# A change to a kernel

A Trainium2 kernel in Tile. Each change is traced through the code before it is run; then its result is given, and at the end why.

## The inputs

From the reference program:

~~~python
D_MODEL = 1024
BATCH = 1
SEQ = 256
DEPTH = 2
HEAD_DIM = 64
ROPE_DIM = HEAD_DIM // 4
ROPE_THETA = 500000.0
NORM_EPS = 1e-6
Q_BLOCK = 128
SCALE = HEAD_DIM ** -0.5
NEG = -1e30
FORCE = 1e9
NSA_HEADS = 5
CMP_BLOCK = 32
CMP_STRIDE = 16
CMP_HIDDEN = 128
SLC_BLOCK = 64
SLC_TOPN = 16
WIN = 512
DSA_HEADS = 5
IDX_HEADS = 8
IDX_DIM = 32
IDX_ROPE_DIM = IDX_DIM // 4
DSA_TOPK_MAX = 256
DIL_PAIRS = ((128, 1), (512, 4), (2048, 16))
DIL_HEADS_PER_GROUP = 2
DIL_HEADS = len(DIL_PAIRS) * DIL_HEADS_PER_GROUP
DIL_KEYS = DIL_PAIRS[0][0] // DIL_PAIRS[0][1] + 1
D_MIX = (NSA_HEADS + DSA_HEADS + DIL_HEADS) * HEAD_DIM
D_FF = 2816
CONV_WIDTH = 3
IN_SPLITS = (
    NSA_HEADS * HEAD_DIM,
    HEAD_DIM, HEAD_DIM,
    HEAD_DIM, HEAD_DIM,
    HEAD_DIM, HEAD_DIM,
    3 * NSA_HEADS,
    DSA_HEADS * HEAD_DIM, HEAD_DIM, HEAD_DIM,
    IDX_HEADS * IDX_DIM, IDX_DIM, IDX_HEADS,
    DIL_HEADS * HEAD_DIM, DIL_HEADS * HEAD_DIM, DIL_HEADS * HEAD_DIM,
)
GDN_CHUNK = 64
def setup_inputs(seed=0):
    out = dict(first_inputs(seed))
    for name, value in second_inputs(seed + 1).items():
        if name != "x":
            out[name + "_2"] = value
    return out
def setup_inputs(seed=0):
    import zlib
    import numpy as np
    out = dict(_drawn_inputs(seed))
    spreads = {}
    factors = {'cmp_pos': 6.229,
     'norm2_g': 3.509,
     'conv_b': 4.936,
     'final_g': 5.023,
     'ada_b_2': 3.641,
     'gdn_norm_2': 26.247,
     'mlstm_i_bias_2': 64.0,
     'mlstm_norm_2': 8.0}
    for name, (base, spread) in spreads.items():
        noise = np.random.default_rng([zlib.crc32(name.encode()), seed]).standard_normal(out[name].shape)
        drawn = base * np.exp(spread * noise) if base else spread * noise
        out[name] = __import__('jax').numpy.asarray(drawn.astype(out[name].dtype))
    for name, factor in factors.items():
        out[name] = (out[name] * factor).astype(out[name].dtype)
    return out
~~~

## The kernel

This version passes the check below. Parts that the changes do not touch are left out, as marked.

~~~python
import math
from contextlib import ExitStack
import ml_dtypes
import numpy as np
import concourse.bass as bass
import concourse.tile as tile
from concourse import mybir
from concourse._compat import with_exitstack
F32 = mybir.dt.float32
F32R = mybir.dt.float32r
BF16 = mybir.dt.bfloat16
AF = mybir.ActivationFunctionType
ALU = mybir.AluOpType
AX = mybir.AxisListType
PSUM = bass.MemoryType.PSUM
P = 128
T = 256
# ... lines 18 to 21 left out
HD = 64
SC = HD ** -0.5
# ... lines 24 to 46 left out
def _const_table():
# ... lines 48 to 94 left out
    first = ("tri", "rc", "rs", "ric", "ris", "cmpm", "sel")
    out = []
    for keys in ([k for k in parts if k not in first], first):
        off, at = {}, 0
# ... lines 99 to 101 left out
        out.append((np.concatenate([parts[k].astype(np.float32) for k in keys], 1), off))
    return out + [masks.astype(ml_dtypes.bfloat16)]
(CONST, COFF), (CONST1, COFF1), MASKS = _const_table()
def _layout(I):
# ... lines 106 to 109 left out
    col = lambda v: c(v.reshape(v.shape[:-1] + (v.shape[-1] // P, P)).swapaxes(-1, -2))
# ... lines 111 to 113 left out
    offs, at = {}, 0
# ... lines 115 to 137 left out
    def down(w):
        s = w.shape[:-2]
# ... lines 140 to 150 left out
    out["adab"] = col(g("ada_b"))
    out["lng"] = col(g("ln_g"))
    out["lnb"] = col(g("ln_b"))
    out["w13"] = up(g("ffn_w13"))
    out["w2"] = down(g("ffn_w2"))
    out["wo2"] = wout(g("w_out").reshape(2, 16, HD, D)[:, MIX2].reshape(2, D, D))
    w = g("w_in")
    gates = np.zeros((2, D, P), w.dtype)
    for r, at in ((0, 1152), (32, 1158), (64, 3474), (96, 3468)):
        gates[:, :, r:r + 6] = w[:, :, at:at + 6]
    fm = np.concatenate([gates, w[:, :, 0:1152], w[:, :, 1548:2060], w[:, :, 2316:3084]], 2)
    out["wf"] = c(fm.reshape(2, KT, P, 10, 2, P).transpose(0, 3, 2, 4, 1, 5).reshape(2, 10, P, 2048))
    for name, at, n in (("wz", 1164, 384), ("wvb", 2060, 256), ("wvc", 3084, 384), ("woc", 3480, 384)):
        out[name] = c(w[:, :, at:at + n].reshape(2, 2, 4, P, n).transpose(0, 1, 3, 2, 4).reshape(2, 2, P, 4 * n))
# ... lines 165 to 172 left out
    out["gnorm"] = c(np.broadcast_to(g("gdn_norm")[:, None, :], (2, P, HD)))
# ... lines 174 to 176 left out
def model(ctx: ExitStack, tc: tile.TileContext, A, plan):
    nc = tc.nc
    V, S, G, E = nc.vector, nc.scalar, nc.gpsimd, nc.tensor
    cp = ctx.enter_context(tc.tile_pool(name="const", bufs=1))
    wp = ctx.enter_context(tc.tile_pool(name="weights", bufs=3))
# ... lines 182 to 194 left out
    cst = cp.tile([P, CONST.shape[1]], F32, name="cst")
# ... lines 196 to 203 left out
    ident, ones = C("ident"), C("ones")
# ... lines 205 to 207 left out
    tritb = cp.tile([P, P], BF16, name="tritb")
    G.tensor_copy(tritb, C("triT"))
    identb = cp.tile([P, P], BF16, name="identb")
    G.tensor_copy(identb, ident)
    tc.cur_priority = now
    trib = cp.tile([P, P], BF16, name="trib")
    def small(name, shape):
        t = cp.tile([P] + list(shape), F32, name="sm_" + name)
        nc.scalar.dma_start(t, A[name])
        return t
    def bank(tag, n, name):
        return pp.tile([P, 512], F32, tag=tag, name=name, bufs=n)
# ... lines 220 to 241 stand in the diff
        if block[0] == 1:
            return (mm_t, s_t, mm_t, pt_t, s_t, mm_t, s_t, o_t)[wide[0] % 8](name)
        return (mm_t, s_t, mm_t, pt_t, mm_t, s_t, o_t)[wide[0] % 7](name)
    def at_once(steps, ahead=5000, n=1):
        now = tc.cur_priority
        tc.cur_priority = now - ahead
        with ExitStack() as after:
            for j, step in enumerate(steps):
                ins = step()
                if j < n:
                    after.enter_context(tc.issue_after(ins.ins))
        tc.cur_priority = now
    more = [wp]
# ... lines 255 to 259 left out
    def move(op, dst, src):
        if z(op) == "S":
            S.copy(dst, src)
        else:
            on(op).tensor_copy(dst, src)
# ... lines 265 to 276 left out
    def raw_t(shape):
        turn[0] += 1
        return more[(turn[0] - 1) // 2 % len(more)].tile(shape, F32, tag="wraw", name="wraw", bufs=2)
    def wload(ap, n, cuts=None, calm=False, pool=""):
        if early:
            raw = early.pop()
# ... lines 283 to 286 left out
        if (len(more) > 1 or spare[0]) and not calm:
            beside(quota[1])
        cuts = cuts or (n // 2, n // 2)
        out, at = [], 0
        for w in cuts:
            r = raw[:, at:at + w]
            at += w
            cnt[0] += 1
            q, n = (more[1], 2) if len(more) > 1 and cnt[0] % 6 > 3 else (wp, 4)
            h = q.tile([P, w], F32R, tag="wh", name="wh", bufs=n)
            S.copy(h, r)
            lo = q.tile([P, w], F32R, tag="wl", name="wl", bufs=n)
            (G if pool[len(out):len(out) + 1] == "G" else V).tensor_tensor(lo, r, h.bitcast(F32), ALU.subtract)
            out.append((h, lo))
# ... lines 301 to 303 left out
    def split(hi, lo, src):
        S.copy(hi, src)
        V.tensor_tensor(lo, src, hi.bitcast(F32), ALU.subtract)
    def mm3(ps, ah, al, bh, bl, first, last):
        E.matmul(ps, ah, bh, start=first, stop=False)
        E.matmul(ps, ah, bl, start=False, stop=False)
        E.matmul(ps, al, bh, start=False, stop=last)
# ... lines 311 to 314 left out
    def big(j, shape, dt, name):
        return sp.tile(shape, dt, tag=f"big{j}", name=name)
    tpm = [None]
    class Stats:
# ... lines 319 to 330 left out
        def add(self, x, late=0, two=False):
# ... lines 332 to 334 left out
            sq = self.acc[:, 0, :] if k == 0 else cur
            if self.p is not None:
# ... lines 337 to 340 left out
                else:
                    S.mul(xh, x, pk)
# ... lines 343 to 345 left out
            S.activation(sq, x, AF.Square)
            if 0 < k < KT - 1:
                V.tensor_tensor(self.acc[:, 0, :], self.acc[:, 0, :], sq, ALU.add)
# ... lines 349 to 356 left out
            if k == KT - 1:
                self.ps = s_t("stat")
                tc.cur_priority = now + late
                if self.tok:
                    for tt in range(2):
                        ts = slice(tt * P, tt * P + P)
# ... lines 363 to 367 left out
                todo = [(0, self.acc[:, 0, :]), (0, sq)]
                if self.mean:
                    todo[1:1] = [(T, self.acc[:, 1, :]), (T, x)]
                for j, (o, a) in enumerate(todo):
                    E.matmul(self.ps[:, o:o + T], ones, a, start=j == 0, stop=a is sq or a is x, skip_group_check=True)
                tc.cur_priority = now
        def mean_rstd(self):
            m = tp.tile([P, T], F32, tag="mean", name="mean", bufs=1)
            r = tp.tile([P, T], F32, tag="rstd", name="rstd", bufs=1)
            S.activation(r, self.ps[:, T:], AF.Square, scale=1.0 / D)
# ... lines 378 to 380 left out
            S.activation(r, r, AF.Exp, scale=-0.5)
            return m, r
        def rstd(self):
            n = 2 if self.tok else T
            r = tp.tile([P, n], F32, tag="rtok" if self.tok else "rstd", name="rstd", bufs=1)
            S.activation(r, self.ps[:, 0:P:64] if self.tok else self.ps[:, 0:T], AF.Ln, bias=eps6, scale=1.0 / D)
            S.activation(r, r, AF.Exp, scale=-0.5)
# ... lines 388 to 393 left out
    def accumulate(ps, wh, wl, hh, hl, k0, n, last, together=False):
        sl = lambda k: slice(k * P, k * P + P)
        low = lambda k: E.matmul(ps, wl[:, sl(k)], hh[:, k0 + k, :], start=False, stop=last and k == n - 1)
# ... lines 397 to 403 left out
    def fm_cols(pre, ap, name, gets, pool=""):
        out = []
        for c, (wh, wl) in enumerate(wload(ap, 2048, pool=pool)):
            ps = gets[c](name)[:, 0:T + 2]
            accumulate(ps, wh, wl, pre[0], pre[1], 0, KT, True, True)
            out.append(ps)
        return out
    def fm_pair(hh, hl, ap, name, get=None, together=False, pool=""):
        ps = (get or mm_t)(name).rearrange("p (c t) -> p c t", c=2)
        for c, (wh, wl) in enumerate(wload(ap, 2048, pool=pool)):
# ... lines 414 to 419 stand in the diff
            allot(z("share"), 34)
            ffn_in(mp, hh, hl, up, down, conv, r, begin, pre)
            more.pop()
    def ffn_in(mp, hh, hl, up, down, conv, r, begin, pre):
        mh = mp.tile([P, NF, T], F32R, tag="mh", name="mh")
        ml = mp.tile([P, NF, T], F32R, tag="ml", name="ml")
        for f in range(NF):
            first = pre is not None and f < z("npre")
            if first:
# ... lines 429 to 433 left out
            if conv is not None:
# ... lines 435 to 439 left out
                S.activation(y, a, AF.Identity, bias=cw[:, 3:4], scale=cw[:, 2:3])
# ... lines 441 to 444 left out
            elif first:
# ... lines 446 to 452 left out
            m = mp.tile([P, T], F32, tag="md", name="md", bufs=3)
            if first:
# ... lines 455 to 460 left out
        for n in range(KT):
            ps = any_t("down")[:, :T]
            k = 0
            for hf in range(2):
                for wh, wl in wload(down[n, hf], 1408, (768, 640), n > KT - 3):
                    m = wh.shape[1] // P
# ... lines 467 to 472 left out
    def proj_tok(hh, hl, ap, n, l, pool=("", "")):
        ps = [mm_t("pt"), mm_t("pt")]
        k = 0
        for hf in range(2):
            for wh, wl in wload(ap[l, hf], 4 * n, pool=pool[hf]):
                for kk in range(2):
                    s = slice(kk * n, kk * n + n)
                    for tt in range(2):
                        ts = slice(tt * P, tt * P + P)
# ... lines 482 to 484 left out
    def rope(dst, src, h, r, cname):
        a, b = C(cname + "c"), C(cname + "s")
        a = a.rearrange("p (t r) -> p t r", t=2)[:, :, None, :].to_broadcast([P, 2, h, r])
        b = b.rearrange("p (t r) -> p t r", t=2)[:, :, None, :].to_broadcast([P, 2, h, r])
# ... lines 489 to 491 left out
        for tt in range(2):
            V.tensor_tensor(t1[:, tt], src[:, tt], a[:, tt], ALU.mult)
            V.tensor_tensor(t2[:, tt, :, 0:q], src[:, tt, :, q:r], b[:, tt, :, 0:q], ALU.mult)
            V.tensor_tensor(t2[:, tt, :, q:r], src[:, tt, :, 0:q], b[:, tt, :, q:r], ALU.mult)
            V.tensor_tensor(dst[:, tt], t1[:, tt], t2[:, tt], ALU.add)
    def to_T(dst, srcs, scale=None):
        for i in range(0, len(srcs), 2):
            grp = srcs[i:i + 2]
            ps = pt_t("tr")
            w = grp[0].shape[2]
            for j, s in enumerate(grp):
                for tt in range(2):
                    E.transpose(ps[:w, j * T + tt * P:j * T + tt * P + P], s[:, tt, :], ident)
            d = dst[:w, i:i + len(grp), :]
            s = ps[:w, :len(grp) * T].rearrange("p (a t) -> p a t", t=T)
            if scale is None:
# ... lines 508 to 517 stand in the diff
                steps.append(lambda ps=ps: E.matmul(ps.rearrange("p (b s) -> p b s", b=3)[:, 0:3:2, :], identb, trib[:, None, :].to_broadcast([P, 2, P]),
                                                    start=True, stop=False, skip_group_check=True))
            else:
                steps.append(lambda ps=ps: E.matmul(ps, mask[0], mask[1], start=True, stop=False, skip_group_check=True))
        for tt in (1, 0):
            W = P * (tt + 1)
# ... lines 524 to 530 stand in the diff
            c = slice(tt * P, tt * P + P * (tt + 1))
            for j, ps in enumerate(pss):
                V.tensor_reduce(md[:, 0, tt, j:j + 1], ps[:, c], AX.X, ALU.max, negate=True)
                S.activation(p[:, j, c], ps[:, c], AF.Exp, bias=md[:, 0, tt, j:j + 1], accum_out=md[:, 1, tt, j:j + 1])
        return p, md
    def recip(md, n, gate=None):
        c = tpm[0].tile([P, 2, 2], F32, tag="cf", name="cf", bufs=4)
        V.reciprocal(c[:, :, 0:n], md[:, 1, :, 0:n])
# ... lines 539 to 545 stand in the diff
                if block[0] == 1 and z("pc")[2 * j + tt] == "S":
                    S.mul(w, w, c[:, tt, j:j + 1])
                else:
                    V.tensor_scalar(w, w, c[:, tt, j:j + 1], None, ALU.mult)
        pts = tpm[0].tile([P, 768], F32, tag="pts", name="pts", bufs=2 if block[0] == 1 else 1)
        for b in range(2):
            pt = pt_t()
            w = T if b == 0 else P
            for j in range(n):
                for i in range(w // P):
                    src = p[:, j, i * P:i * P + P] if b == 0 else p[:, j, 2 * P:3 * P]
                    E.transpose(pt[:, j * w + i * P:j * w + i * P + P], src, ident)
            nc.any.tensor_copy(pts[:, b * 512:b * 512 + n * w], pt[:, 0:n * w])
        steps = []
# ... lines 560 to 581 stand in the diff
        G.memset(win, 0.0)
        ps = proj_tok(hh, hl, A["wi0"], 440, l, z("w")[0])
        k0 = mp.tile([P, 2, 440], F32, tag="k0", name="k0")
        for tt in range(2):
            S.mul(k0[:, tt, :], ps[tt][:, :440], rt[:, tt:tt + 1])
# ... lines 587 to 591 left out
        S.activation(gate, k0[:, :, 296:312], AF.Exp, scale=-1.0)
        V.tensor_scalar(gate, gate, 1.0, None, ALU.add)
        V.reciprocal(gate, gate)
        gate5 = mp.tile([P, 3, 2, 5], F32, tag="gate5", name="gate5")
        V.tensor_copy(gate5, gate[:, :, 0:15].rearrange("p t (h b) -> p b t h", b=3))
        ik4 = mp.tile([P, 2, 4, 32], F32, tag="ik4", name="ik4")
        G.tensor_copy(ik4, k0[:, :, None, 256:288].to_broadcast([P, 2, 4, 32]))
        iqT = mp.tile([P, 2, T], F32, tag="iqT", name="iqT")
        to_T(iqT, [k0[:, :, 0:128], k0[:, :, 128:256]])
        kvT = mp.tile([P, T], F32, tag="kvT", name="kvT")
        ps = pt_t("tr")
        for tt in range(2):
            E.transpose(ps[:, tt * P:tt * P + P], ik4[:, tt].rearrange("p a d -> p (a d)"), ident)
            E.transpose(ps[:, T + tt * P:T + tt * P + P], k0[:, tt, 312:440], ident)
        ikT = mp.tile([P, T], F32, tag="ikT", name="ikT")
        nc.any.tensor_copy(ikT, ps[:, 0:T])
        nc.any.tensor_copy(kvT, ps[:, T:])
# ... lines 609 to 613 left out
        for b in range(2):
            n = 15
            src = kv[:, b * 16:b * 16 + 240].rearrange("p (n j) -> p j n", j=16)
            for c in range(2):
                r = slice(c * 64, c * 64 + 64)
                V.tensor_tensor(win[r, b * 16:b * 16 + 16, c * 16:c * 16 + n], src[r], cpos[r, b * 16:b * 16 + 16, None].to_broadcast([64, 16, n]), ALU.add)
        hps = o_t("hid")
        w1 = []
        for b in range(2):
# ... lines 623 to 627 left out
            w1.append(t)
        now = tc.cur_priority
        tc.cur_priority = now - 600
        for j in range(31, -1, -1):
            o = j % 4 * 32
            E.matmul(hps[o:o + 32, 0:P], win[:, j, :], w1[j // 16][:, (j % 16) * P:(j % 16) * P + P],
                     start=j >= 28, stop=j < 4, tile_position=(0, o))
# ... lines 635 to 637 left out
        xps = pt_t("hidT")
# ... lines 639 to 645 left out
        S.activation(hy, hy, AF.Exp, scale=-2.0 * math.sqrt(2.0 / math.pi))
# ... lines 647 to 650 left out
        V.tensor_copy(hidT[:, 1, 1:4, :], hidT[:, 1, 0:1, :].to_broadcast([P, 3, 32]))
        w2 = tpm[0].tile([P, 192], F32, tag="cw2", name="cw2", bufs=1)
        nc.scalar.dma_start(w2, A["cw2"][l])
        cps = pt_t("kvc")
        E.matmul(cps[:, 0:16], w2[:, 0:128], hidT[:, 0, 0, 0:16], start=True, stop=True)
        for j in range(2):
            r = slice(j * 64, j * 64 + 64)
            V.tensor_scalar(kcd[r, j, :], cps[r, 0:16], SC, None, ALU.mult)
        cps = pt_t("kvc")
        E.matmul(cps[:, 0:64], hidT[:, 1].rearrange("p a n -> p (a n)"), w2[:, 128:192], start=True, stop=True)
        for j in range(4):
            r = slice(j * 32, j * 32 + 32)
            nc.any.tensor_copy(vcd[r, j, :], cps[r, 0:64])
        tc.cur_priority += z("x") - mb[0]
        mb[0] = z("x")
        selb = mp.tile([P, 384], BF16, tag="selb", name="selb")
        for tt in (0, 1):
            W = P * (tt + 1)
            acc = mp.tile([P, W], F32, tag=f"iacc{tt}", name="iacc")
            pss = [t("ix")[:, 0:2 * W].rearrange("p (h w) -> p h w", w=W) for t in (o_t, s_t, s_t, s_t)]
            at_once([lambda i=i, j=j: E.matmul(pss[j][:, i, :], iqT[j * 32:j * 32 + 32, i, tt * P:tt * P + P], ikT[j * 32:j * 32 + 32, 0:W],
                                               start=True, stop=True, skip_group_check=True, tile_position=(j * 32, 0))
                     for i in range(2) for j in (3, 2, 1, 0)])
            for j, ps in enumerate(pss):
                rl = tpm[0].tile([P, 2, W], F32, tag="rl", name="rl", bufs=2)
                S.activation(rl, ps, AF.Relu)
                for i in range(2):
                    h = i * 4 + j
                    if h == 0:
                        if tt:
                            V.tensor_scalar(acc[:, 0:P], rl[:, 0, 0:P], wix[:, tt, 0:1], None, ALU.mult)
                        V.scalar_tensor_tensor(acc[:, tt * P:W], rl[:, 0, tt * P:W], wix[:, tt, 0:1], C("tri"), ALU.mult, ALU.add)
# ... lines 683 to 689 left out
            V.scalar_tensor_tensor(selb[:, tt * P:tt * P + W], acc, -2e30, later[:, T - W:T], ALU.is_gt, ALU.add)
# ... lines 691 to 693 left out
        ps = proj_tok(hh, hl, A["wi1"], 512, l, z("w")[1])
        k1 = mp.tile([P, 2, 512], F32, tag="k1", name="k1")
        for tt in range(2):
            S.mul(k1[:, tt, :], ps[tt], rt[:, tt:tt + 1])
        v = k1.rearrange("p t (h d) -> p t h d", d=HD)[:, :, :, 0:16]
        rope(v, v, 8, 16, "r")
# ... lines 700 to 708 stand in the diff
        k2 = mp.tile([P, 2, 512], F32, tag="k2", name="k2")
        for tt in range(2):
# ... lines 711 to 722 stand in the diff
        spare[0] = adaw
        allot(z("share"), 6)
        tc.cur_priority += z("n") - mb[0]
        mb[0] = z("n")
        om = mp.tile([P, 5, T], F32, tag="om", name="om")
        cps = s_t("sc")[:, 0:160].rearrange("p (t h n) -> p t h n", t=2, h=5)
# ... lines 729 to 735 stand in the diff
        mx = mp.tile([P, 2, 5], F32, tag="cmx", name="cmx")
        b16 = lambda: mx[:, :, :, None].to_broadcast([P, 2, 5, 16])
        V.tensor_reduce(mx, sc, AX.X, ALU.max)
        V.tensor_scalar(mx, mx, -1e29, None, ALU.max)
        V.tensor_tensor(sc, sc, b16(), ALU.subtract)
        S.activation(sc, sc, AF.Exp)
        V.tensor_reduce(mx, sc, AX.X, ALU.add)
# ... lines 743 to 769 stand in the diff
        for i in range(2):
            o = o_t()[:, 0:T]
            nsa(i, 2, o)
            keep(i, o)
        o = o_t()[:, 0:T]
        nsa(2, 1, o)
        nc.any.tensor_copy(om[0:64, 4, :], o[0:64])
        tc.cur_priority += z("d") - mb[0]
        mb[0] = z("d")
        for j in (3, 4):
            ps = proj_tok(hh, hl, A[f"wi{j}"], 384, l, z("w")[j])
            cq = mp.tile([P, 2, 384], F32, tag="k0" if j == 3 else "k1", name="cq")
            for tt in range(2):
                S.mul(cq[:, tt, :], ps[tt][:, :384], rt[:, tt:tt + 1])
            v = cq.rearrange("p t (h d) -> p t h d", d=HD)[:, :, :, 0:16]
            rope(v, v, 6, 16, "r")
            if j == 3:
                cqT = mp.tile([P, 3, T], F32, tag="aqT", name="cqT")
# ... lines 788 to 795 stand in the diff
            o = o_t()[:, 0:T]
            dsa(i, 2, o)
            keep(2 + i, o)
        o = o_t()[:, 0:T]
        dsa(2, 1, o)
        nc.any.tensor_copy(om[64:128, 4, :], o[0:64])
        tc.cur_priority += z("e") - mb[0]
        mb[0] = z("e")
        ps = proj_tok(hh, hl, A["wi5"], 384, l, z("w")[5])
        cv = mp.tile([P, 2, 384], F32, tag="cv", name="cv")
        for tt in range(2):
# ... lines 807 to 813 stand in the diff
        mn = mp.tile([P, 4], F32, tag="dmn", name="dmn")
        gl = lambda a: a.rearrange("p g x -> p x g")
        bm = lambda: mn[:, None, :].to_broadcast([P, 3, 4])
        V.tensor_reduce(mn, gl(ma[:, 0]), AX.X, ALU.min)
        e = mp.tile([P, 3, 4], F32, tag="de", name="de")
# ... lines 819 to 826 left out
        def dil(g):
            o = o_t()[:, 0:T]
            apply_p(pm[g][0], e[:, g, :].rearrange("p (t h) -> p t h", t=2), 2,
                    lambda j, b: cv[:, b, (2 * g + j) * HD:(2 * g + j + 1) * HD], o, True, True)
            return o[:, None, :]
        for g in range(3):
            outs.append((5 + g, 1, lambda g=g: dil(g)))
        return outs
    def mix_out(outs, wo, consume, hs=None):
        hh, hl = hs or new_h()
        for k, n, src in outs:
            if callable(src):
                src = src()
            split(hh[:, k:k + n, :], hl[:, k:k + n, :], src)
        acc = [mm_t("wo") for _ in range(3)] + [s_t("wo")]
        def part(n, k0, k1, w):
            wh, wl = w
            ps = acc[n // 2][:, (n % 2) * T:(n % 2) * T + T]
            for k in range(k0, k1):
                s = slice((k - k0) * P, (k - k0) * P + P) if hs else slice(k * P, k * P + P)
                E.matmul(ps, wh[:, s], hh[:, k, :], start=k == 0 and n % 2 == 0, stop=False, skip_group_check=True)
                E.matmul(ps, wh[:, s], hl[:, k, :], start=False, stop=False, skip_group_check=True)
                E.matmul(ps, wl[:, s], hh[:, k, :], start=False, stop=k == KT - 1, skip_group_check=True)
            if k1 == KT:
# ... lines 851 to 867 left out
    class Modulation:
        def __init__(self, layers):
# ... lines 870 to 872 left out
            self.first = self.todo[0] if self.todo else None
# ... lines 874 to 882 left out
        def step(self):
            l, j = self.todo.pop(0)
            if not self.ready and not self.loaded and (l, j) == self.first:
# ... lines 886 to 888 left out
            self.loaded.append((l, j, w))
# ... lines 890 to 893 left out
        def add(self):
            l, j, w = self.loaded.pop(0)
# ... lines 896 to 915 left out
    def affine(mod, s, g, b):
# ... lines 917 to 920 left out
        if mod is not None:
            sh = mod[:, s * 24:s * 24 + 8]
            sc = mod[:, s * 24 + 8:s * 24 + 16]
# ... lines 924 to 930 left out
    def norm_h(m, r, aff, last=False):
# ... lines 932 to 971 left out
    def token_mix(mp, l, hh, hl, pre):
# ... lines 973 to 979 left out
        def sigmoid(dst, src):
            S.activation(dst, src, AF.Exp, scale=-1.0)
            S.activation(dst, dst, AF.Ln, bias=1.0)
            S.activation(dst, dst, AF.Exp, scale=-1.0)
        def conv_silu(ps, cw, dst=None):
            y = tpm[0].tile([P, T], F32, tag="y4", name="y4")
            S.activation(y, ps, AF.Identity, scale=cw[:, 3:4])
# ... lines 987 to 990 left out
            dst = th if dst is None else dst
            V.tensor_tensor(dst, th, y, ALU.mult)
            return dst
# ... lines 994 to 1017 left out
        S.activation(gy, g0, AF.Identity, bias=sb[:, 0:1], scale=sg)
        ge = mp.tile([P, T], F32, tag="r1", name="ge")
        S.activation(ge, gy, AF.Abs)
        S.activation(ge, ge, AF.Exp, scale=-1.0)
        S.activation(ge, ge, AF.Ln, bias=1.0)
# ... lines 1023 to 1033 left out
        for tt in range(2):
            ps = pt_t("tm")
            E.transpose(ps[:, 0:128], r1[:, tt * P:tt * P + P], ident)
            E.transpose(ps[:, 128:160], r2[96:128, tt * P:tt * P + P], ident[96:128, 96:128], )
# ... lines 1038 to 1040 left out
        V.tensor_tensor(gbi[:, 0], tm[:, :, 32:38], tm[:, :, 0:6], ALU.subtract)
        V.tensor_copy(gbi[:, 1], tm[:, :, 128:134])
        V.tensor_scalar(gbi[:, 2], tm[:, :, 96:102], -1.0, None, ALU.mult)
        V.tensor_tensor(gbi[:, 3], tm[:, :, 64:70], tm[:, :, 96:102], ALU.add)
        S.activation(gbi[:, 3], gbi[:, 3], AF.Exp, scale=-1.0)
# ... lines 1046 to 1056 stand in the diff
            return dd
        qk = mp.tile([P, 3, 2, T], F32, tag="qk", name="qk")
        f = [ypre[:, j, :] for j in range(3)]
        for j in range(2, 5):
            f += list(pair(j, {"x": x_t, "o": o_t, "s": s_t}.get(z("pfb")[j - 1])))
        ln = mp.tile([P, 2, 2, 6], F32, tag="ln", name="ln")
        for c in range(2):
            ps = pt_t("l2")
            for i in range(3):
                t = conv_silu(f[3 * c + i], gcv[:, 3 * c + i, :], qk[:, i, c, :])
                sq = tpm[0].tile([P, T], F32, tag="y4", name="sq4")
                S.activation(sq, t, AF.Square)
                for tt in range(2):
                    o = i * P + tt * 64
                    E.matmul(ps[:, o:o + 64], sq[:, tt * P:tt * P + P], C("ones2")[:, 32:96], start=True, stop=True)
            sums = ps[:, 0:384].rearrange("p (i t n) -> p t i n", i=3, t=2)[:, :, :, 0:64:32]
            S.activation(ln[:, c].rearrange("p t (i a) -> p t i a", a=2), sums, AF.Ln, bias=(eps64, eps6)[c], scale=(64.0, 1.0)[c])
        q2 = mp.tile([P, 2, 6], F32, tag="q2", name="q2")
        S.activation(q2, ln[:, 0], AF.Exp, scale=-1.0)
        kn = mp.tile([P, 2, 6], F32, tag="kn", name="kn")
        S.activation(kn, ln[:, 1], AF.Exp, scale=0.5)
        V.tensor_tensor(gbi[:, 0], gbi[:, 0], ln[:, 1], ALU.subtract)
        V_ = mp.tile([P, 2, 384], F32, tag="vgd", name="vgd")
        for i in range(3):
            t = conv_silu(f[6 + i], gcv[:, 6 + i, :])
            ps = pt_t("vt")
            for tt in range(2):
                E.transpose(ps[:, tt * P:tt * P + P], t[:, tt * P:tt * P + P], ident)
            V.tensor_tensor(V_[:, :, i * P:i * P + P].rearrange("p t (a d) -> p t a d", d=HD),
                            ps[:, 0:256].rearrange("p (t a d) -> p t a d", t=2, a=2),
                            kn[:, :, 2 * i:2 * i + 2, None].to_broadcast([P, 2, 2, HD]), ALU.mult)
        pab = [big(j, [P, 3, 2, 384], F32, "pa") for j in range(2)]
        pa = lambda h: pab[h // 3][:, h % 3]
        half = [slice(0, 64), slice(64, 128)]
        for i in range(3):
# ... lines 1092 to 1098 stand in the diff
                    c = slice(0, T) if t0 == 0 else slice(T, 384)
                    V.tensor_tensor(pa(2 * i + a)[:, :, c], pss[a], dd[a][:, None, c].to_broadcast([P, 2, w]), ALU.mult)
        hd = lambda x: x.rearrange("p (h d) -> p h d", d=HD)
        now = tc.cur_priority
        def aside(key):
            if z(key) is not None:
                tc.cur_priority = now + z(key)
        aside("bs")
        ps = proj_tok(hh, hl, A["woc"], 384, l, z("woc"))
        so = mp.tile([P, 2, 384], F32, tag="so", name="so")
        for tt in range(2):
            sigmoid(so[:, tt, :], ps[tt][:, 0:384])
        aside("bm")
        qb = mp.tile([P, 2, T], F32, tag="qb", name="qb")
        kb = mp.tile([P, 2, T], F32, tag="kb", name="kb")
        for i, t in enumerate(pair(5)):
            nc.any.tensor_copy(qb[:, i, :], t)
        for i, t in enumerate(pair(6)):
            nc.any.tensor_scalar_mul(kb[:, i, :], t, SC)
        ps = proj_tok(hh, hl, A["wvb"], 256, l, z("wvb"))
        vb = mp.tile([P, 2, 256], F32, tag="vb", name="vb")
        for tt in range(2):
# ... lines 1121 to 1127 stand in the diff
        f = []
        for j in range(7, 10):
            f += list(pair(j))
        qc = mp.tile([P, 6, T], F32, tag="qk", name="qc")
        for i in range(6):
            conv_silu(f[i], mcv[:, i, :], qc[:, i, :])
        va = mp.tile([P, 2, 6, 65], F32, tag="va", name="va")
        G.memset(va[:, :, :, 64:65], 1.0)
        ps = proj_tok(hh, hl, A["wvc"], 384, l, z("wvc"))
        for tt in range(2):
            nc.any.tensor_copy(va[:, tt, :, 0:64], hd(ps[tt][:, 0:384]))
# ... lines 1139 to 1145 stand in the diff
            for a in range(2):
                h = 2 * i + a
                dd = decay(lambda t0: gbi[:, 2, t0, h:h + 1], lambda j: gbi[:, 1, j, h:h + 1], o_t)
                V.scalar_tensor_tensor(pm[:, h, :], pss[a], SC, dd, ALU.mult, ALU.mult)
        aside("bo")
        for tt in range(2):
            o = (o_t, s_t)[tt]("mo")
            for h in range(6):
                hs = slice(h * 65, h * 65 + 65)
                for j in range(tt + 1):
                    lt = pm[:, h, tt * P:tt * P + P] if j == 0 else pm[:, h, 256:384]
                    E.matmul(o[:, hs], lt, va[:, j, h, :], start=j == 0, stop=j == tt)
# ... lines 1158 to 1163 left out
            V.tensor_tensor(hd(x), ov[:, :, 0:64], r[:, :, None].to_broadcast([P, 6, HD]), ALU.mult)
# ... lines 1165 to 1167 left out
            V.tensor_scalar(mu, mu, 1.0 / HD, None, ALU.mult)
            V.tensor_tensor(hd(x), hd(x), mu[:, :, None].to_broadcast([P, 6, HD]), ALU.subtract)
            sq = mp.tile([P, 384], F32, tag="msq", name="msq")
            S.activation(sq, x, AF.Square)
            V.tensor_reduce(r, hd(sq), AX.X, ALU.add)
            S.activation(r, r, AF.Ln, bias=eps6, scale=1.0 / HD)
            S.activation(r, r, AF.Exp, scale=-0.5)
            V.tensor_tensor(hd(x), hd(x), r[:, :, None].to_broadcast([P, 6, HD]), ALU.mult)
            on("mn").tensor_tensor(mixc[:, tt, :], x, mnorm, ALU.mult)
        aside("bz")
        ps = proj_tok(hh, hl, A["wz"], 384, l, z("wz"))
        zs = mp.tile([P, 2, 384], F32, tag="zs", name="zs")
        for tt in range(2):
            sigmoid(zs[:, tt, :], ps[tt][:, 0:384])
            V.tensor_tensor(zs[:, tt, :], zs[:, tt, :], ps[tt][:, 0:384], ALU.mult)
            on("gn").tensor_tensor(hd(zs[:, tt, :]), hd(zs[:, tt, :]), gnorm[:, None, :].to_broadcast([P, 6, HD]), ALU.mult)
# ... lines 1184 to 1186 left out
        at = lambda h, j: pa(h)[:, 1, (0 if j == 0 else 256):(128 if j == 0 else 384)]
        aT = mp.tile([P, 12, 32], F32, tag="aT", name="aT")
        for j in range(2):
            for b in range(4):
                r = slice(b * 32, b * 32 + 32)
                for g in range(2):
                    nc.any.tensor_copy(aT[r, 6 * g:6 * g + 6].rearrange("p (h j) n -> p h j n", j=2)[:, :, j, :], pab[g][r, :, 1, j * 256 + b * 32:j * 256 + b * 32 + 32])
        bc = lambda n, w: C(n)[:, None, :].to_broadcast([P, 12, w])
# ... lines 1195 to 1201 left out
        for i in range(15, 0, -1):
            V.stream_shuffle(bq[:, :, i:], u16[:, :, i:], [i] * 16 + [16 + i] * 16)
            V.tensor_tensor(bq[:, :, i:], bq[:, :, i:], a16[:, :, i:i + 1].to_broadcast([P, 12, 16 - i]), ALU.mult)
# ... lines 1205 to 1211 left out
        blk = [(slice(b * 32, b * 32 + 32), (b * 32, b * 32)) for b in range(4)]
        ym = mp.tile([P, 12, 32], F32, tag="ym", name="ym")
        py = fl(x_t("py"))
        for i in range(12):
            for r, tpn in blk:
                E.matmul(py[r, i, :], aT[r, i, :], xx[r, 0, i, :], start=True, stop=True, tile_position=tpn)
        V.tensor_tensor(ym, py, bc("lev16", 32), ALU.mult)
        py = fl(x_t("py"))
        for i in range(12):
            for r, tpn in blk:
                E.matmul(py[r, i, :], xx[r, 1, i, :], ym[r, i, :], start=True, stop=True, tile_position=tpn)
# ... lines 1223 to 1225 left out
        for a in range(2):
            lo, hi = slice(a * 64, a * 64 + 32), slice(a * 64 + 32, a * 64 + 64)
            V.tensor_copy(tt64[lo, :, 0:32], xx[lo, 1])
            V.tensor_copy(tt64[hi, :, 32:64], xx[hi, 1])
        py = fl(x_t("py"))
        for i in range(12):
            for a in range(2):
                lo, hi = slice(a * 64, a * 64 + 32), slice(a * 64 + 32, a * 64 + 64)
                E.matmul(py[hi, i, :], at(i // 2, i % 2)[lo, hi], xx[lo, 0, i, :], start=True, stop=True, tile_position=(a * 64, a * 64 + 32))
        for a in range(2):
            hi = slice(a * 64 + 32, a * 64 + 64)
            V.tensor_scalar(ym[hi], py[hi], -1.0, None, ALU.mult)
        py = fl(x_t("py"))
        for i in range(12):
            for a in range(2):
                lo, hi = slice(a * 64, a * 64 + 32), slice(a * 64 + 32, a * 64 + 64)
                E.matmul(py[lo, i, :], ym[hi, i, :], xx[hi, 1, i, :], start=True, stop=True, tile_position=(a * 64 + 32, a * 64))
        for a in range(2):
            lo = slice(a * 64, a * 64 + 32)
# ... lines 1245 to 1248 left out
        for b in range(4):
# ... lines 1250 to 1254 left out
            else:
                ps = x_t("aw")
                for m in range(1 - j, 1 + a):
                    for h in range(6):
                        hs = slice(h * 64, h * 64 + 64)
                        if m == 0:
                            lt, rh, tpn = pa(h)[:, 1, P + a * 64:P + a * 64 + 64], w_[:, 0, hs], (0, a * 64)
                        else:
                            lt, rh, tpn = at(h, j)[0:64, 64:128], w_[0:64, j, hs], (0, 64)
# ... lines 1264 to 1271 left out
        for tt in range(2):
            o = (x_t, o_t)[tt]("go")
            for h in range(6):
                hs = slice(h * 64, h * 64 + 64)
                for j in range(tt + 1):
                    lt = pa(h)[:, 0, tt * P:tt * P + P] if j == 0 else pa(h)[:, 0, 256:384]
                    E.matmul(o[:, hs], lt, w_[:, j, hs], start=j == 0, stop=j == tt)
            sq = mp.tile([P, 384], F32, tag="gsq", name="gsq")
# ... lines 1280 to 1285 left out
            S.activation(r, r, AF.Exp, scale=-0.5)
            V.tensor_tensor(hd(sq), hd(o[:, 0:384]), r[:, :, None].to_broadcast([P, 6, HD]), ALU.mult)
            on("ga").tensor_tensor(mixa[:, tt, :], sq, zs[:, tt, :], ALU.mult)
        tc.cur_priority = now
        def turn(m, i):
            ps = pt_t("mt")
            w = 2 if i == 0 else 1
            for j in range(w):
                for tt in range(2):
                    E.transpose(ps[:, j * T + tt * P:j * T + tt * P + P], m[:, tt, (i + j) * P:(i + j + 1) * P], ident)
# ... lines 1296 to 1313 left out
    def load(name, pat, shape, pool=None):
        t = (pool or cp).tile(shape, F32, name="c_" + name)
# ... lines 1316 to 1322 left out
    mix2c = [load("gcv", "l p f j -> p l f j", [P, 2, 9, 4]), load("mcv", "l p f j -> p l f j", [P, 2, 6, 4]),
             load("gb", "l p j -> p l j", [P, 2, 2]), load("gnorm", "l p d -> p l d", [P, 2, HD]),
# ... lines 1325 to 1328 left out
    one = ExitStack()
# ... lines 1330 to 1337 left out
    c1 = one.enter_context(tc.tile_pool(name="const1", bufs=1))
    cst1[0] = c1.tile([P, CONST1.shape[1]], F32, name="cst1")
# ... lines 1340 to 1351 left out
    dilb = masks[:, 0:9 * P].rearrange("p (g s) -> p g s", g=3)
    later, negb = masks[:, 9 * P:11 * P], masks[:, 12 * P:]
# ... lines 1354 to 1357 left out
    for i, (kind, l) in enumerate(plan):
        of[0] = SETTINGS[i]
        if kind not in ("mix1", "ffn1") and block[0] == 1:
            one.close()
            phase.close()
            own[0] = ctx.enter_context(tc.tile_pool(name="psum2", bufs=1, space=PSUM))
            block[0] = 2
        if kind == "mix1":
            cur = st[0] or cur_stats(False, n1g[:, l], True)
# ... lines 1367 to 1373 stand in the diff
                beside(quota[0])
                ada[0].finish()
                spare[0] = None
                hs = [big(j, [P, KT, T], F32R, "mixh") for j in range(2)]
# ... lines 1378 to 1382 left out
        else:
            if st[0] is None:
# ... lines 1385 to 1398 left out
            else:
                with tc.tile_pool(name="tok", bufs=1) as mp, tc.tile_pool(name="tokt", bufs=3) as tpm[0], tc.tile_pool(name="kdiag2", bufs=1) as kdp:
# ... lines 1401 to 1404 left out
    if block[0] == 1:
        one.close()
        phase.close()
    kind, l = plan[-1]
    if kind not in ("mix1", "ffn1"):
# ... lines 1410 to 1413 left out
        norm_h(*st[0].mean_rstd(), fin, last=True)
# ... lines 1415 to 1418 left out
def kernel(**inputs):
# ... lines 1420 to 1423 left out
    A = {k: nc.dram_tensor(k, v.shape, mybir.dt.from_np(v.dtype), kind="ExternalInput").ap() for k, v in arrays.items()}
# ... lines 1425 to 1430 left out
~~~

## The check

Each version is built for the chip and then run in the instruction-level simulator with its race detector on. The run must end, and the outputs must be finite and agree with the reference within bounds. A version can fail by a data race, a semaphore race, a deadlock, NaN or inf, wrong values, a read of memory that it has not written, or a refusal by the build. The simulator fills memory that was never written with NaN and refuses most reads of bytes that still belong to an earlier tile. Tile gives a tile its slot at its first write; tiles of one tag take their slots in the order in which the code first writes them, while other ready work may be reordered; a deadlock over slots is found when the kernel is built. The race detector takes semaphore waits and drains, with what follows from them, as order. Queue order serves between TensorE's matmuls and transposes, except in the row-tile case below; on another engine it does not order a compute instruction's write after an earlier compute instruction's read, whatever the distance. It also counts as data races, when nothing orders them, two engines on one PSUM bank and 32-partition quadrant, reads included; two matmuls from different row tiles of one tiling mode into one bank and quadrant; and two Pool instructions in which different Q7 cores both read or both write the same 16 partitions, the cores being counted from each operand's start partition. A wait on an engine's compute instruction covers its earlier compute instructions. Most reads of SBUF or PSUM bytes last written under another tensor's name are refused, padding included.

## Change 1, to the kernel above

~~~diff
--- before.py
+++ after.py
@@ -220,22 +220,27 @@
     block = [1]
     phase = ExitStack()
     own = [phase.enter_context(tc.tile_pool(name="psum1", bufs=1, space=PSUM))]
-    turns = [0]
-    def from_own(tag, name):
-        return own[0].tile([P, 512], F32, tag=tag, name=name, bufs=1)
+    halves = []
     def mm_t(name="mm"):
         return bank("mm", 3, name)
+    def pair_t(name):
+        if block[0] == 1:
+            return [s_t(name), s_t(name)]
+        halves.clear()
+        t = own[0].tile([P, 2, 512], F32, tag="s", name=name, bufs=1)
+        return [t[:, 0, :], t[:, 1, :]]
     def s_t(name="s"):
-        turns[0] += 1
-        if block[0] == 1 and turns[0] % 3 == 0:
-            return from_own("s3", name)
-        return bank("s", 2, name)
+        if block[0] == 1:
+            return own[0].tile([P, 512], F32, tag="s", name=name, bufs=3)
+        if not halves:
+            halves.extend(pair_t(name))
+        return halves.pop()
     def pt_t(name="pt"):
         return bank("pt", 1, name)
     def o_t(name="o"):
         return bank("o", 1, name)
     def x_t(name="x"):
-        return from_own("x", name)
+        return own[0].tile([P, 512], F32, tag="x", name=name, bufs=1)
     wide = [0]
     def any_t(name):
         wide[0] += 1
@@ -414,6 +419,7 @@
             accumulate(ps[:, c, :], wh, wl, hh, hl, 0, KT, True, together)
         return ps
     def ffn(hh, hl, up, down, conv, r, begin, pre=None):
+        halves.clear()
         with tc.tile_pool(name="mid", bufs=1) as mp:
             more.append(mp)
             turn[0] = cnt[0] = 0
@@ -508,10 +514,10 @@
                 nc.any.tensor_copy(d, s)
             else:
                 nc.any.tensor_scalar_mul(d, s, scale)
-    def scores(q, k, n, mask):
+    def scores(q, ks, n, mask):
         p = tpm[0].tile([P, 2, 384], F32, tag="p", name="p", bufs=4 if block[0] == 1 else 2)
         md = tpm[0].tile([P, 2, 2, 2], F32, tag="md", name="md", bufs=6)
-        pss = [s_t()[:, 0:384] for _ in range(n)]
+        pss = [ps[:, 0:384] for ps in (pair_t("s") if n == 2 else [s_t()])]
         steps = []
         for ps in pss[::-1]:
             if mask is None:
@@ -524,7 +530,7 @@
             for j, ps in enumerate(pss):
                 r = slice(j * 64, j * 64 + 64)
                 steps.append(lambda tt=tt, W=W, j=j, ps=ps, r=r: E.matmul(
-                    ps[:, tt * P:tt * P + W], q[r, tt * P:tt * P + P], k[r, 0:W], start=False, stop=tt == 0,
+                    ps[:, tt * P:tt * P + W], q[r, tt * P:tt * P + P], ks[j][r, 0:W], start=False, stop=tt == 0,
                     skip_group_check=True, tile_position=(j * 64, 0)))
         at_once(steps, n=n)
         for tt in (1, 0):
@@ -539,7 +545,7 @@
         if gate is not None:
             V.tensor_tensor(c[:, :, 0:n], c[:, :, 0:n], gate, ALU.mult)
         return c
-    def apply_p(p, c, n, vs, o, first, last, more=[]):
+    def apply_p(p, c, n, vs, o, first, last, more=[], one=False):
         for j in range(n):
             for tt in range(2):
                 w = p[:, j, tt * P:tt * P + P * (tt + 1)]
@@ -560,22 +566,11 @@
         for b in (1, 0):
             w = T if b == 0 else P
             for j in range(n):
-                steps.append(lambda b=b, w=w, j=j: E.matmul(
-                    o[j * 64:j * 64 + 64, T - w:T], vs(j, b), pts[:, b * 512 + j * w:b * 512 + j * w + w],
-                    start=first and b == 1, stop=last and b == 0, skip_group_check=True, tile_position=(0, j * 64)))
-        at_once(steps + more, 3000)
-    def to_kT(dst, lo, hi, scale):
-        ps = pt_t("kd")
-        for tt in range(2):
-            s = slice(tt * P, tt * P + P)
-            E.transpose(ps[:lo.shape[2], s], lo[:, tt, :], ident)
-            if hi is not None:
-                E.transpose(ps[:, T + tt * P:T + tt * P + P], hi[:, tt, :], ident)
-        if hi is None:
-            nc.any.tensor_scalar_mul(dst, ps[:, 0:T], scale)
-        else:
-            V.tensor_scalar(dst[0:64], ps[0:64, 0:T], scale, None, ALU.mult)
-            S.mul(dst[64:128], ps[64:128, T:2 * T], scale)
+                at = 0 if one else j * 64
+                steps.append(lambda b=b, w=w, j=j, at=at: E.matmul(
+                    o[at:at + 64, T - w:T], vs(j, b), pts[:, b * 512 + j * w:b * 512 + j * w + w],
+                    start=first and b == 1 and (j == 0 or not one), stop=last and b == 0, skip_group_check=True, tile_position=(0, at)))
+        at_once(steps[:n] + more + steps[n:], 3000)
     def hybrid(mp, l, hh, hl, rt, kcd, vcd, pcd):
         mb = [0]
         win = mp.tile([P, 32, 32], F32, tag="cv", name="win")
@@ -700,9 +695,13 @@
         q1T = mp.tile([P, 3, T], F32, tag="q1T", name="q1T")
         to_T(q1T, [k1[:, :, 0:128], k1[:, :, 128:256], k1[:, :, 256:384]])
         ksT, kwT, bkT = (mp.tile([P, T], F32, tag=n, name=n) for n in ("ksT", "kwT", "bkT"))
-        to_kT(ksT, k1[:, :, 320:448], k1[:, :, 256:384], SC)
-        to_kT(kwT, k1[:, :, 384:512], k1[:, :, 320:448], SC)
-        to_kT(bkT, k1[:, :, 448:512], k1[:, :, 384:512], SC)
+        lo, hi = slice(0, 64), slice(64, 128)
+        ps = pt_t("kd")
+        for tt in range(2):
+            E.transpose(ps[:, tt * P:tt * P + P], k1[:, tt, 384:512], ident)
+        for dst, src, first in ((ksT, q1T[:, 2, :], hi), (kwT, ps[:, 0:T], lo), (bkT, ps[:, 0:T], hi)):
+            V.tensor_scalar(dst[first], src[first], SC, None, ALU.mult)
+            S.mul(dst[lo if first is hi else hi], src[first], SC)
         tc.cur_priority += z("b") - mb[0]
         mb[0] = z("b")
         ps = proj_tok(hh, hl, A["wi2"], 512, l, z("w")[2])
@@ -711,12 +710,13 @@
             S.mul(k2[:, tt, :], ps[tt], rt[:, tt:tt + 1])
         aqT = mp.tile([P, 3, T], F32, tag="aqT", name="aqT")
         to_T(aqT, [k2[:, :, 0:128], k2[:, :, 128:256]])
-        to_T(aqT[:, 2:3], [k2[:, :, 256:320]])
+        to_T(aqT[:, 2:3], [k2[:, :, 256:384]])
         v = k2[:, :, 0:320].rearrange("p t (h d) -> p t h d", d=HD)[:, :, :, 0:16]
         rope(v, v, 5, 16, "r")
         arT = mp.tile([P, 3, T], F32, tag="arT", name="arT")
         to_T(arT, [k2[:, :, 0:128], k2[:, :, 128:256]])
-        to_T(arT[:, 2:3], [k2[:, :, 256:320]])
+        to_T(arT[:, 2:3], [k2[:, :, 256:384]])
+        V.tensor_copy(arT[64:128, 2, :], arT[0:64, 2, :])
         def adaw(shape):
             turn[0] += 1
             return big(turn[0] % 2, shape, F32, "adaw")
@@ -729,7 +729,7 @@
         for tt in range(2):
             for h in (0, 2):
                 E.matmul(cps[:, tt, h:h + 2, :], aqT[:, h // 2, tt * P:tt * P + P], kcd, start=True, stop=True)
-            E.matmul(cps[:, tt, 4, :], aqT[0:64, 2, tt * P:tt * P + P], kcd[0:64, 0, :], start=True, stop=True)
+            E.matmul(cps[:, tt, 4, :], aqT[:, 2, tt * P:tt * P + P], kcd[:, 0, :], start=True, stop=True)
         sc = mp.tile([P, 2, 5, 16], F32, tag="csc", name="csc")
         cm4 = C("cmpm").rearrange("p (t n) -> p t n", t=2)
         V.tensor_tensor(sc, cps, cm4[:, :, None, :].to_broadcast([P, 2, 5, 16]), ALU.add)
@@ -743,27 +743,31 @@
         V.tensor_scalar(mx, mx, 1e-30, None, ALU.max)
         V.reciprocal(mx, mx)
         V.tensor_tensor(mx, mx, gate5[:, 0], ALU.mult)
-        V.tensor_tensor(pcd[:, :, :, 0:16], sc, b16(), ALU.mult)
+        V.tensor_tensor(pcd[:, :, 0:5, 0:16], sc, b16(), ALU.mult)
         ptp = pt_t("cpt")
         for tt in range(2):
             E.transpose(ptp[:, tt * P:tt * P + P], pcd[:, tt, 0:4, :].rearrange("p h n -> p (h n)"), ident)
-            E.transpose(ptp[0:32, T + tt * P:T + tt * P + P], pcd[:, tt, 4, :], ident)
+            E.transpose(ptp[:, T + tt * P:T + tt * P + P], pcd[:, tt, 4:8, :].rearrange("p h n -> p (h n)"), ident)
         pts = mp.tile([P, 2, T], F32, tag="cpts", name="cpts")
-        V.tensor_copy(pts[:, 0, :], ptp[:, 0:T])
-        V.tensor_copy(pts[0:32, 1, :], ptp[0:32, T:2 * T])
+        V.tensor_copy(pts, ptp.rearrange("p (a t) -> p a t", a=2))
         def nsa(i, n, o):
             comp = []
             for a in range(n):
                 h = 2 * i + a
-                lt, rh = (vcd[:, h, :], pts[:, 0, :]) if h < 4 else (vcd[0:32, 0, :], pts[0:32, 1, :])
+                lt, rh = vcd[:, h % 4, :], pts[:, h // 4, :]
                 comp.append(lambda a=a, lt=lt, rh=rh: E.matmul(o[a * 64:a * 64 + 64, :], lt, rh, start=False, stop=False,
                                                                skip_group_check=True, tile_position=(0, a * 64)))
+            if n == 1:
+                p, md = scores(arT[:, i, :], [ksT, kwT], 2, None)
+                c = recip(md, 2, gate5[:, 1:3, :, 2 * i].rearrange("p b t -> p t b"))
+                apply_p(p, c, 2, lambda j, b: k2[:, b, 384 + j * HD:448 + j * HD], o, True, True, comp, one=True)
+                return
             for br, k, vcol in ((1, ksT, 384), (2, kwT, 448)):
-                p, md = scores(arT[:, i, :], k, n, None)
+                p, md = scores(arT[:, i, :], [k, k], n, None)
                 c = recip(md, n, gate5[:, br, :, 2 * i:2 * i + n])
                 apply_p(p, c, n, lambda j, b: k2[:, b, vcol:vcol + HD], o, br == 1, br == 2, comp if br == 1 else [])
         def dsa(i, n, o):
-            p, md = scores(q1T[:, i, :], bkT, n, (negb, selb))
+            p, md = scores(q1T[:, i, :], [bkT, bkT], n, (negb, selb))
             apply_p(p, recip(md, n), n, lambda j, b: k2[:, b, 320:384], o, True, True)
         def keep(k, o):
             nc.any.tensor_copy(om[:, k, :], o)
@@ -788,8 +792,7 @@
                 to_T(cqT, [cq[:, :, a * P:a * P + P] for a in range(3)])
             else:
                 ckT = mp.tile([P, 3, T], F32, tag="ckT", name="ckT")
-                for a in range(3):
-                    to_kT(ckT[:, a], cq[:, :, a * P:a * P + P], None, SC)
+                to_T(ckT, [cq[:, :, a * P:a * P + P] for a in range(3)], SC)
         tc.cur_priority += z("s") - mb[0]
         mb[0] = z("s")
         for i in range(2):
@@ -807,7 +810,7 @@
             S.mul(cv[:, tt, :], ps[tt][:, :384], rt[:, tt:tt + 1])
         pm = []
         for g in range(3):
-            pm.append(scores(cqT[:, g, :], ckT[:, g], 2, (identb, dilb[:, g])))
+            pm.append(scores(cqT[:, g, :], [ckT[:, g]] * 2, 2, (identb, dilb[:, g])))
         ma = mp.tile([P, 2, 3, 4], F32, tag="dma", name="dma")
         for g in range(3):
             V.tensor_copy(ma[:, :, g, :], pm[g][1].rearrange("p a t h -> p a (t h)"))
@@ -1046,11 +1049,9 @@
         def decay(col, bias, get):
             ps = get("dec")
             for c, t0 in ((0, 0), (1, 1), (2, 1)):
-                d = c != 1
-                o = ps[:, c * P:c * P + P]
-                E.matmul(o, col(t0).to_broadcast([P, P]), ident, start=True, stop=not d, is_transpose=True, skip_group_check=True)
-                if d:
-                    E.matmul(o, identb, tritb, start=False, stop=True, skip_group_check=True)
+                E.matmul(ps[:, c * P:c * P + P], col(t0).to_broadcast([P, P]), ident, start=True, stop=c == 1, is_transpose=True, skip_group_check=True)
+            E.matmul(ps[:, 0:384].rearrange("p (b s) -> p b s", b=3)[:, 0:3:2, :], identb, tritb[:, None, :].to_broadcast([P, 2, P]),
+                     start=False, stop=True, skip_group_check=True)
             dd = mp.tile([P, 384], F32, tag="dec", name="dec", bufs=3)
             S.activation(dd[:, 0:256], ps[:, 0:256], AF.Exp, bias=bias(0))
             S.activation(dd[:, 256:384], ps[:, 256:384], AF.Exp, bias=bias(1))
@@ -1092,7 +1093,7 @@
             dd = [decay(lambda t0: tm[:, t0, h:h + 1], lambda j: gbi[:, 0, j, h:h + 1], (x_t, o_t)[h % 2]) for h in (2 * i, 2 * i + 1)]
             for t0, t1 in ((0, 0), (P, P)):
                 w = T - t1
-                pss = [s_t("sq")[:, 0:2 * w].rearrange("p (c t) -> p c t", c=2) for _ in half]
+                pss = [ps[:, 0:2 * w].rearrange("p (c t) -> p c t", c=2) for ps in pair_t("sq")]
                 at_once([lambda a=a: E.matmul(pss[a], qk[half[a], i, 1, t0:t0 + P], qk[half[a], i, :, t1:T], start=True, stop=True,
                                               tile_position=(a * 64, 0)) for a in (1, 0)])
                 for a in range(2):
@@ -1121,7 +1122,7 @@
             nc.any.tensor_copy(vb[:, tt, :], ps[tt][:, 0:256])
         for i in range(2):
             o = o_t()[:, 0:T]
-            p, md = scores(qb[:, i, :], kb[:, i, :], 2, None)
+            p, md = scores(qb[:, i, :], [kb[:, i, :]] * 2, 2, None)
             apply_p(p, recip(md, 2), 2, lambda j, b: vb[:, b, (2 * i + j) * HD:(2 * i + j + 1) * HD], o, True, True)
             nc.any.tensor_copy(om[:, i, :], o)
         aside("bi")
@@ -1139,7 +1140,7 @@
         aside("bp")
         pm = mp.tile([P, 6, 384], F32, tag="pm", name="pm")
         for i in range(3):
-            pss = [s_t("sm")[:, 0:384] for _ in half]
+            pss = [ps[:, 0:384] for ps in pair_t("sm")]
             at_once([lambda a=a, t0=t0, c=c: E.matmul(pss[a][:, c], qc[half[a], 3 + i, t0:t0 + P], qc[half[a], i, t0:T], start=True, stop=True,
                                                       tile_position=(a * 64, 0), skip_group_check=True)
                      for t0, c in ((0, slice(0, T)), (P, slice(T, 384))) for a in (1, 0)])
@@ -1367,7 +1368,7 @@
             rt = cur.rstd()
             with tc.tile_pool(name="hyb", bufs=1) as mp, tc.tile_pool(name="hybt", bufs=3) as tpm[0], tc.tile_pool(name="kdiag", bufs=1) as kdp:
                 zs = {}
-                for nm, shape in (("kcd", [P, 2, 16]), ("vcd", [P, 4, 64]), ("pcd", [P, 2, 5, 32])):
+                for nm, shape in (("kcd", [P, 2, 16]), ("vcd", [P, 4, 64]), ("pcd", [P, 2, 8, 32])):
                     zs[nm] = kdp.tile(shape, F32, name=nm)
                     G.memset(zs[nm], 0.0)
                 mix = hybrid(mp, l, cur.hh, cur.hl, rt, **zs)
~~~

### Trace

1. The hunks, in order.
 - PSUM getters: `s_t` moves to `own[0]`. In block 1 it is tag "s" with bufs=3. In block 2 it hands out halves of one [P,2,512] tile with bufs=1. `pair_t` and `halves` are new.
 - `ffn`: `halves.clear()`.
 - `scores`: takes a list `ks` and gets its banks from `pair_t`.
 - `apply_p`: `one` puts both j on rows 0:64, and `more` moves between the b=1 and b=0 steps. `to_kT` is removed.
 - ksT, kwT, bkT: built from `q1T[:, 2, :]` and one "kd" bank.
 - aqT/arT: chunk 2 is now 128 wide, and rows 64:128 of arT are copied over.
 - `cps` h=4: K goes from 64 to 128.
 - pcd/pts: pcd grows to 8 heads and pts is copied whole. `nsa` with n=1 fuses two branches.
 - ckT: built through `to_T`.
 - `decay`: three transposes, then one mask matmul over blocks 0 and 2.
 - "sq" and "sm" banks come from `pair_t`; pcd is allocated as [P,2,8,32].

2. PSUM space. Shared tags: mm 3 + pt 1 + o 1 = 5 banks. Block 1 adds s 3 for 8. Block 2 adds one 4 KiB tile (2 banks) and x 1, for 8. It fits exactly.

3. Does the halves scheme deadlock in block 2? The first `s_t` allocates a tile and pops half 1, the second pops half 0, the third allocates again. In `mix_out`, "wo" may take the last half of an old tile and "stat" a new one. The old tile's reads do not need the stat matmul, so they can precede it. `pair_t` drops a left-over half, and an unused half blocks nothing. No cycle appears on the printed lines. Whether a stat tile from psum1 is read after `phase.close()` is decided by lines left out, so nothing is concluded there.

4. Block 1 "ix": `(o_t, s_t, s_t, s_t)` holds three s tiles live, and three buffers exist. First writes run j=3,2,1,0, and slots follow first writes. Enough.

5. ksT and its neighbours. `q1T[:, 2, :]` holds k1 columns 256:384, so rows 64:128 are 320:384, which is what both halves of ksT held before. The "kd" bank holds 384:512: rows 0:64 (384:448) serve kwT and rows 64:128 (448:512) serve bkT. Both halves of each are written, by V and S. V and S read the same bank, but these are accesses of one tensor, which Tile serializes. The values match.

6. aqT, arT, cps. aqT rows 64:128 now hold k2 columns 320:384. The h=4 product uses `kcd[:, 0, :]`, whose rows 64:128 stay at the memset zero, because only `kcd[r, j, :]` is written. They add zero. For arT, `V.tensor_copy(arT[64:128, 2, :], arT[0:64, 2, :])` follows the transpose copy, so head 4 sits in both halves.

7. pcd. Heads 5:8 and columns 16:32 keep zero from `G.memset(zs[nm], 0.0)`. All four 128-column blocks of `ptp` are written before the whole copy. `vcd[:, 0, :]` is finite and zero outside rows 0:32. No unwritten bytes are read.

8. Fused `nsa(2, 1, o)`. j=0 is q rows 0:64 with ksT, j=1 is rows 64:128 with kwT, in two banks. The gate `gate5[:, 1:3, :, 4]` rearranged to [P, t, b] matches `c[:, tt, j]`. Values come from 384:448 and 448:512. In `o`, the order is b=1 j=0 with start, b=1 j=1 accumulating, comp over all 256 columns, then b=0. Columns 0:128 have clear bits when comp arrives and are overwritten; columns 128:256 accumulate; the b=0 steps then add. Correct. For n=2, the two j starts write rows 0:64 and 64:128, which are different quadrants, so neither clears the other.

9. ckT: `to_T` with SC copies groups of two and one; the shapes agree.

10. `decay`. The code is now:
 `for c, t0 in ((0, 0), (1, 1), (2, 1)): E.matmul(ps[:, c * P:c * P + P], ..., start=True, stop=c == 1, is_transpose=True, ...)`
 followed by one matmul into `ps[...][:, 0:3:2, :]` with `start=False`. `ps` is a [P,512] fp32 tile, so all three blocks lie in one 2 KiB bank over all four quadrants. Do the bits of block 0 survive until the mask matmul? The Trainium skill's PSUM page states that a start matmul clears the written-bits of the whole bank on the quadrants it writes, whichever columns it writes, and that a matmul without start then overwrites where the bit is clear.

11. By hand:
 - c=0 start: bits set on columns 0:128.
 - c=1 start: the whole bank's bits clear, then 128:256 are set. Block 0's data stay but its bits are clear.
 - c=2 start: all clear again, then 256:384 are set.
 - Mask matmul, start=False: columns 256:384 accumulate, as intended. Columns 0:128 have clear bits, so `identb.T @ tritb` overwrites the transposed column values.

 Does the stop flag save it? That page says stop has no effect. In the old loop the mask matmul followed its own transpose before the next start, which closed this hazard; the regrouping removes that. The mask matmul writes blocks 0 and 2, so here it follows both of their transposes, and the later of those two has cleared the other's bits: no schedule helps.

12. Consequence. `S.activation(dd[:, 0:256], ps[:, 0:256], AF.Exp, bias=bias(0))` gives exp(mask + bias) in block 0, without the per-column term. This enters `pa` for every Gated DeltaNet head, through its first 128×128 block, and `pm` for every mLSTM head. The mLSTM part is partly hidden by its row normalisation, but the `pa` factors are not: the triangular solve uses them. The bytes are written and ordered, so neither a race nor an unwritten read is reported. Could exp overflow? The missing term offsets a cumulative gate sum over at most 128 steps. If that sum passed about 88 the result would be inf, but the gate parameters are not printed.

13. "sq" and "sm" banks: two halves in separate banks for row tiles 0 and 64. No row-tile conflict arises.

14. Weighing: the hybrid block's changes trace as equal to the old ones, and the bank plan fits. The `decay` fault is certain on every schedule. The forecast is finite but wrong values, with overflow to inf as the lesser possibility.

Verdict before the run: it gives wrong values (chance of passing: 4 in 100).

### Result

The version produced NaN or inf.

~~~text
NonfiniteError: dt.float32@dec_11034_set:[[512, 128], [1, 256]]_acted has 1770 nonfinite elements, 5.401611328125%
~~~

## Trying a fix

Steps 10 to 12 found this fault. `dec_11034` is `decay`'s PSUM bank; `[[512, 128], [1, 256]]` is the first Exp's `ps[:, 0:256]`. The 1770 nonfinite elements of 128 × 256 are 5.4%: the overflow from the lost column term. Only the first transpose may clear bits.

~~~diff
--- before.py
+++ after.py
@@ -1050,5 +1050,5 @@
             ps = get("dec")
             for c, t0 in ((0, 0), (1, 1), (2, 1)):
-                E.matmul(ps[:, c * P:c * P + P], col(t0).to_broadcast([P, P]), ident, start=True, stop=c == 1, is_transpose=True, skip_group_check=True)
+                E.matmul(ps[:, c * P:c * P + P], col(t0).to_broadcast([P, P]), ident, start=c == 0, stop=c == 1, is_transpose=True, skip_group_check=True)
             E.matmul(ps[:, 0:384].rearrange("p (b s) -> p b s", b=3)[:, 0:3:2, :], identb, tritb[:, None, :].to_broadcast([P, 2, P]),
                      start=False, stop=True, skip_group_check=True)
~~~

The first transpose clears the bank's bits and sets block 0; the other two find their columns clear, overwrite them and set their bits. The single mask matmul then adds to blocks 0 and 2, so Exp again gets the column term. Order, banks and tiles stay as they were. The risk is an fp32 transpose without start being handled otherwise, or wrong values in later code that the overflow hid; neither seems likely. Chance of passing: 87 in 100.

The patched version passed the check.

The run confirms that one clear, by the first transpose, lets the shared mask matmul add to blocks 0 and 2; the patched version was not run on a chip. It cures the fault, adds no order and gives up no part of the change: three transposes and one mask matmul remain. The printed lines show no second place to mend. The run does not show which columns had overflowed.

## Why change 1 failed

The deciding rule is on the Trainium skill's PSUM page: a start matmul clears the written-bits of its whole bank on the quadrants it writes, and a later matmul without start overwrites where they are clear. Before the change, each mask matmul followed its own transpose before the next start. By that rule, measured on trn2, a chip would also lose the term (not run).

The trace in hindsight. Steps 10 and 11 reached the cause. The error is in the choice of symptom: step 12 left it open, saying that "the gate parameters are not printed", and step 14 ranked inf as "the lesser possibility".

That ranking took a decay factor without its column term to stay, most likely, of moderate size. The printed code points the other way for the Gated DeltaNet heads. `V.tensor_tensor(gbi[:, 0], tm[:, :, 32:38], tm[:, :, 0:6], ALU.subtract)` puts minus `tm[:, :, 0:6]` into the bias, and `decay` is given the same columns through `tm[:, t0, h:h + 1]`. The two are useful as a difference; losing one side leaves an exponent with no cancellation.

The exact bias values cannot be computed from the printed lines, but the check refuses nonfinite elements already in the intermediate `dec`, so later normalisation could not hide them.

To carry over. When several start matmuls into one PSUM bank are grouped ahead of a shared accumulating matmul, replay the written-bits per block. If a term is lost before an exp, check whether it was cancelling a large bias, since the result may then be inf and not just wrong.
